# A change to a kernel

A Trainium2 kernel in raw Bass. Each change is traced through the code before it is run; then its result is given, and at the end why.

## The inputs

From the reference program:

~~~python
D_MODEL = 1024
BATCH = 1
SEQ = 256
DEPTH = 2
HG_HEADS = 4
HG_DK = 128
HG_DV = 128
HG_K = HG_HEADS * HG_DK
HG_V = HG_HEADS * HG_DV
HG_CHUNK = 64
SG_GROUPS = 4
SG_WIDTH = 512
SG_GROUP_DIM = SG_WIDTH // SG_GROUPS
SG_CHUNK = 128
D_FF = 2816
ALPHA = (2 * DEPTH) ** 0.25
BETA = (8 * DEPTH) ** -0.25
LN_EPS = 1e-5
RMS_EPS = 1e-6
D_IN = 2 * HG_K + 2 * HG_V + 2 * SG_WIDTH + 2 * D_MODEL
IN_SPLITS = (HG_K,
             2 * HG_K,
             2 * HG_K + HG_V,
             2 * HG_K + 2 * HG_V,
             2 * HG_K + 2 * HG_V + SG_WIDTH,
             2 * HG_K + 2 * HG_V + 2 * SG_WIDTH,
             2 * HG_K + 2 * HG_V + 2 * SG_WIDTH + D_MODEL)
D_MIX = D_MODEL
ATT_HEAD_DIM = 64
ATT_WIDTH = D_MIX // 2
ATT_HEADS = ATT_WIDTH // ATT_HEAD_DIM
DILATED_GROUPS = ((128, 1), (512, 4), (2048, 16))
ROPE_THETA = 500000.0
ROPE_DIM = ATT_HEAD_DIM // 4
MLSTM_WIDTH = D_MIX - ATT_WIDTH
MLSTM_HEADS = 4
MLSTM_HEAD_DIM = MLSTM_WIDTH // MLSTM_HEADS
def setup_inputs(seed=0):
    out = dict(first_inputs(seed))
    for name, value in second_inputs(seed + 1).items():
        if name != "x":
            out[name + "_2"] = value
    return out
def setup_inputs(seed=0):
    import zlib
    import numpy as np
    out = dict(_drawn_inputs(seed))
    spreads = {}
    factors = {'hg_norm_g': 22.792,
     'sg_ln_g': 31.261,
     'sg_ln_b': 30.067,
     'sg_bs': 3.69,
     'conv_b_2': 7.493}
    for name, (base, spread) in spreads.items():
        noise = np.random.default_rng([zlib.crc32(name.encode()), seed]).standard_normal(out[name].shape)
        drawn = base * np.exp(spread * noise) if base else spread * noise
        out[name] = __import__('jax').numpy.asarray(drawn.astype(out[name].dtype))
    for name, factor in factors.items():
        out[name] = (out[name] * factor).astype(out[name].dtype)
    return out
~~~

## The kernel

This version passes the check below. Parts that the changes do not touch are left out, as marked.

~~~python
from contextlib import ExitStack
import concourse.bass as bass
from concourse import mybir
ALU = mybir.AluOpType
ACT = mybir.ActivationFunctionType
F32 = mybir.dt.float32
F32R = mybir.dt.float32r
I32 = mybir.dt.int32
P = 128
T = 256
NT = T // P
D = 1024
KD = D // P
DEPTH = 2
D_FF = 2816
FB = 256
STEPS = D_FF // FB
RING = 6
UNIT = 1024
FFN_UNITS = 6 * STEPS
MIX1_UNITS = 60
MIX2_UNITS = 36
LAYER1_TURNS = (2 * FFN_UNITS + MIX1_UNITS) // RING
LAYER2_TURNS = (2 * FFN_UNITS + MIX2_UNITS) // RING
FFN_TURNS = FFN_UNITS // RING
# ... lines 26 to 29 left out
H = 4
# ... lines 31 to 36 left out
PER = dict(
    silu=1, gated=1, h_hi=1, h_lo=1,
    x_turned=4, xt_f32a=8, xt_f32v=8, xt_hi_a=2, xt_hi_v=2, xt_lo=3, xt_lo_p=1, tile0_out=1,
    ln_resid=2, ln_mean=2, ln_ss=2, ln_var=2, ln_rstd=2, ln_xhat=2, x_scaled=2, x_ready=2,
# ... lines 41 to 60 left out
def at(name, turn, which=None):
    return turn * PER[name] + (PER[name] if which is None else which)
def build(nc, A, out):
    ctx = ExitStack()
    with ctx:
        def sb(name, shape, dt=F32):
            return ctx.enter_context(nc.sbuf_tensor(name, shape, dt))
        S = {n: ctx.enter_context(nc.semaphore(n)) for n in PER}
        for n in ("hi_ready", "lo_ready", "weights_used", "x_in", "const_in", "rest_in", "ones_set", "tables_in",
# ... lines 70 to 76 left out
        xh = sb("xh", [P, NT, D])
        r = sb("r", [P, NT, D])
        xt32 = sb("xt32", [P, KD, T])
        xt_hi = sb("xt_hi", [P, KD, T], F32R)
        xt_lo = sb("xt_lo", [P, KD, T], F32R)
        hidden = sb("hidden", [P, 2, NT, FB])
        sil, h32 = hidden[:, 0], hidden[:, 1]
        h_hi = sb("h_hi", [P, NT, FB], F32R)
        h_lo = sb("h_lo", [P, NT, FB], F32R)
        rows = sb("rows", [P, 2, D])
        mt_hi = sb("mt_hi", [P, KD, T], F32R)
        mt_lo = sb("mt_lo", [P, KD, T], F32R)
        const = sb("const", [P, A["shape_constants"].shape[1]])
        sel = sb("sel", [2 * H, 2 * H, P])
# ... lines 91 to 100 left out
            scratch_at[0] += n
            assert scratch_at[0] <= 10240, scratch_at[0]
            return scratch[:, scratch_at[0] - n:scratch_at[0]]
        bank = ctx.enter_context(nc.psum_tensor("bank", [P, 8, 512], F32))
        acc = bank[:, 0:4, :].rearrange("p (t b) n -> p t (b n)", t=NT)
        turned = bank[:, 4:8, :].rearrange("p b (k t) -> p (b k) t", k=2)
# ... lines 107 to 112 stand in the diff
        fwd_mask = const[:, 1408:1664]
        bwd_mask = const[:, 1664:1920]
        cos = const[:, 1920:1936].rearrange("p (i r) -> p i r", i=NT)
        sin = const[:, 1936:1952].rearrange("p (i r) -> p i r", i=NT)
        t_rows = r[:, :, :].rearrange("p a b -> p (a b)")[:, 0:512].rearrange("p (a b) -> p a b", a=4)
        ln_tab = few(2 * 7 * KD).rearrange("p (g e k) -> p g e k", g=2, e=7)
# ... lines 119 to 150 left out
        ta = xh[:, :, :].rearrange("p i d -> p (i d)").rearrange("p (k t) -> p k t", k=KD)
# ... lines 152 to 169 left out
        aqk_t = xh[:, :, :].rearrange("p i d -> p (i d)").rearrange("p (k t) -> p k t", k=KD)
# ... lines 171 to 187 left out
        grow = xh[0:2 * H, :, :].rearrange("p i d -> p (i d)")[:, 0:8 * T].rearrange("p (a t) -> p a t", t=T)
        wg32 = part(KD * NG).rearrange("p (k g) -> p k g", k=KD)
        wg_hi, wg_lo = (m[:, 0, 0:KD * NG].rearrange("p (k g) -> p k g", k=KD) for m in (mt_hi, mt_lo))
        def f32(ap):
            return ap.bitcast(F32)
        def place(turn, c):
            return turn + c // RING, c % RING
        def load(sp, turn, c, src, k):
            t, s = place(turn, c)
            sp.wait_ge(S["lo_ready"], t * RING + (s + 1))
            sp.sem_inc(S["held"], 1)
            sp.dma_start(stage[:, s, :][:, 0:k * src.shape[-1]].rearrange("p (k c) -> p k c", k=k), src)\
              .then_inc(staged[s], 16)
        def split_hi(act, turn, cs, n=UNIT):
            for c in cs:
                t, s = place(turn, c)
                act.wait_ge(staged[s], t * 16 + 16)
                act.wait_ge(S["weights_used"], t * RING + (s + 1))
                act.activation(w_hi[:, s, 0:n], stage[:, s, 0:n], ACT.Copy).then_inc(S["hi_ready"], 1)
        def split_lo(dve, turn, cs, n=UNIT):
            for c in cs:
                t, s = place(turn, c)
                dve.wait_ge(S["hi_ready"], t * RING + (s + 1))
                dve.tensor_tensor(w_lo[:, s, 0:n], stage[:, s, 0:n], f32(w_hi[:, s, 0:n]), ALU.subtract)\
                   .then_inc(S["lo_ready"], 1)
        def used_after(turn, c):
            t, s = place(turn, c)
            return t * RING + (s + 1 + RING)
# ... lines 216 to 219 left out
        def by_feature(pe, o, hi, lo, m_hi, m_lo, first, last):
            pe.matmul(o, hi, m_hi, start=first, stop=False)
            pe.matmul(o, hi, m_lo, start=False, stop=False)
            return pe.matmul(o, lo, m_hi, start=False, stop=last)
        def by_token(pe, o, hi, lo, m_hi, m_lo, first, last):
            pe.matmul(o, m_hi, hi, start=first, stop=False)
            pe.matmul(o, m_hi, lo, start=False, stop=False)
            return pe.matmul(o, m_lo, hi, start=False, stop=last)
        def token_unit(pe, turn, c, m_hi, m_lo, o, first, last):
            hi, lo = unit(pe, turn, c)
            for i in range(NT):
                for b in range(2):
                    mm = by_token(pe, o[:, i, b * 512:(b + 1) * 512], hi[:, b * 512:(b + 1) * 512],
                                  lo[:, b * 512:(b + 1) * 512], m_hi[:, i * P:(i + 1) * P],
                                  m_lo[:, i * P:(i + 1) * P], first, last)
            mm.then_inc(S["weights_used"], 1)
        def token_units_by_tile(pe, turn, cs, parts, o, first, last):
            for i in range(NT):
                for n, c in enumerate(cs):
# ... lines 239 to 241 left out
                    hi, lo = w_hi[:, s, :], w_lo[:, s, :]
                    m_hi, m_lo = parts[n]
                    for b in range(2):
                        mm = by_token(pe, o[:, i, b * 512:(b + 1) * 512], hi[:, b * 512:(b + 1) * 512],
                                      lo[:, b * 512:(b + 1) * 512], m_hi[:, i * P:(i + 1) * P],
                                      m_lo[:, i * P:(i + 1) * P], first and n == 0, last and n == len(cs) - 1)
                    if i == NT - 1:
                        mm.then_inc(S["weights_used"], 1)
                    elif n == len(cs) - 1:
                        mm.then_inc(S["tile0_out"], 1)
        def feature_unit(pe, turn, c, nk, m_hi, m_lo, outs, k0, k1):
            hi, lo = unit(pe, turn, c)
            w = P * len(outs)
            hi = hi[:, 0:nk * w].rearrange("p (k c) -> p k c", k=nk)
            lo = lo[:, 0:nk * w].rearrange("p (k c) -> p k c", k=nk)
            for j, o in enumerate(outs):
                for k in range(nk):
                    mm = by_feature(pe, o, hi[:, k, j * P:(j + 1) * P], lo[:, k, j * P:(j + 1) * P],
                                    m_hi[:, k0 + k, :], m_lo[:, k0 + k, :], k0 + k == 0, k0 + k == k1 - 1)
            mm.then_inc(S["weights_used"], 1)
        def dve_hold(dve, sem, value):
            dve.wait_ge(sem, value)
            dve.sem_inc(S["held"], 1)
        def pe_hold(pe, sem, value):
            pe.wait_ge(sem, value)
            pe.sem_inc(S["held"], 1)
        def pool_hold(pool, sem, value):
            pool.wait_ge(sem, value)
            pool.sem_inc(S["held"], 1)
        def norm_done(n, which=None):
            return at("x_ready", n + 1, which)
        def xhat_done(n, which=None):
            return at("ln_xhat", n + 1, which)
        def sp_ffn(sp, turn, w13, w2):
            def load_gu(turn, i, cs):
                for n, c in enumerate(cs):
                    g, kh = n // 2, n % 2
                    src = w13[kh * 512:(kh + 1) * 512, bass.ds(g * D_FF + i * FB, FB)] if not isinstance(i, int) \
                        else w13[kh * 512:(kh + 1) * 512, g * D_FF + i * FB:g * D_FF + (i + 1) * FB]
# ... lines 281 to 285 left out
                    load(sp, turn, c, src.rearrange("p (k c) -> p k c", k=1), 1)
            load_gu(turn, 0, [0, 1, 2, 3])
            load_gu(turn, 1, [4, 5, 6, 7])
            with sp.Fori(1, STEPS - 1) as i:
                load_w2(turn + i, i - 1, [2, 3])
# ... lines 291 to 305 stand in the diff
                split_hi(act, turn + i, [4, 5, 6, 7])
                act_silu(act, turn + i, 1, step0 + i)
            split_hi(act, turn, [FFN_UNITS - 4, FFN_UNITS - 3])
# ... lines 309 to 326 stand in the diff
                split_lo(dve, turn + i, [4, 5, 6, 7])
                dve.wait_ge(S["h_lo"], step0 + i)
                dve_gate(dve, step0 + i + 1)
            split_lo(dve, turn, [FFN_UNITS - 4, FFN_UNITS - 3])
            dve_h(dve, step0 + (STEPS - 1))
# ... lines 332 to 353 stand in the diff
                pe.wait_ge(S["gated"], step0 + i)
                gate_up(turn + i, [-2, -1, 0, 1])
# ... lines 356 to 362 stand in the diff
                for k in range(KD):
                    mm = pe.transpose(turned_x[:, i, k, :], xh[:, i, k * P:(k + 1) * P], ident)
                    if k % 4 == 3:
                        mm.then_inc(S["x_turned"], 1)
        def dve_turn(dve, n, i, g, b):
# ... lines 368 to 374 left out
            dve.tensor_copy(xt_hi[:, 0:4, t], xt32[:, 0:4, t]).then_inc(S["xt_hi_v"], 1)
            dve.wait_ge(S["xt_hi_v"], at("xt_hi_v", n, i + 1))
            dve.tensor_tensor(xt_lo[:, 0:4, t], xt32[:, 0:4, t], f32(xt_hi[:, 0:4, t]), ALU.subtract)\
               .then_inc(S["xt_lo"], 1)
            if i == NT - 1:
                dve.wait_ge(S["xt_hi_a"], at("xt_hi_a", n, i + 1))
                dve.tensor_tensor(xt_lo[:, 4:8, t], xt32[:, 4:8, t], f32(xt_hi[:, 4:8, t]), ALU.subtract)\
                   .then_inc(S["xt_lo"], 1)
        def pool_turn(pool, n):
            pool.wait_ge(S["xt_hi_a"], at("xt_hi_a", n, 1))
            pool.tensor_tensor(xt_lo[:, 4:8, 0:P], xt32[:, 4:8, 0:P], f32(xt_hi[:, 4:8, 0:P]), ALU.subtract)\
                .then_inc(S["xt_lo_p"], 1)
        def act_turn(act, n, i, g, b):
            t = slice(i * P, (i + 1) * P)
            act.wait_ge(S["x_turned"], at("x_turned", n, 2 * i + 2))
            for k in range(4, 8):
                act.activation(xt32[:, k, t], turned_x[:, i, k, :], ACT.Identity, scale=g[:, k:k + 1],
                               bias=0.0 if b is None else b[:, k:k + 1]).then_inc(S["xt_f32a"], 1)
            act.wait_ge(S["xt_f32a"], at("xt_f32a", n, 4 * i + 4))
            act.activation(xt_hi[:, 4:8, t], xt32[:, 4:8, t], ACT.Copy).then_inc(S["xt_hi_a"], 1)
# ... lines 395 to 397 left out
        def dve_layer_norm(dve, n, turn, out_at, gb):
            def residual(i):
                if i == 0:
                    dve.wait_ge(S["tile0_out"], at("tile0_out", n))
                    dve.wait_ge(S["x_ready"], norm_done(n - 1))
                else:
                    dve.wait_ge(S["weights_used"], out_at)
                dve.scalar_tensor_tensor(r[:, i, :], x[:, i, :], 2 * ALPHA, acc[:, i, :], ALU.mult, ALU.add,
# ... lines 406 to 413 left out
            def normalise(i):
                dve.wait_ge(S["ln_rstd"], at("ln_rstd", n, i + 1))
                dve.tensor_scalar(xh[:, i, :], r[:, i, :], mean[:, i:i + 1], rstd[:, i:i + 1], ALU.add,
                                  ALU.mult).then_inc(S["ln_xhat"], 1)
# ... lines 418 to 426 left out
        def act_layer_norm(act, n):
            for i in range(NT):
                act.wait_ge(S["ln_mean"], at("ln_mean", n, i + 1))
                act.activation(xh[:, i, :], r[:, i, :], ACT.Square, bias=mean[:, i:i + 1],
# ... lines 431 to 436 left out
        def pool_residual(pool, n):
            pool_hold(pool, S["rows"], at("rows", n))
            for i in range(NT):
                pool.wait_ge(S["ln_xhat"], xhat_done(n, i + 1))
                pool.tensor_tensor(x[:, i, :], xh[:, i, :], rows[:, 0, :], ALU.mult).then_inc(S["x_scaled"], 1)
            for i in range(NT):
                pool.wait_ge(S["x_scaled"], at("x_scaled", n, i + 1))
                pool.tensor_tensor(x[:, i, :], x[:, i, :], rows[:, 1, :], ALU.add).then_inc(S["x_ready"], 1)
# ... lines 445 to 465 left out
        def pe_mix1(pe, L, turn, xt):
# ... lines 467 to 469 left out
            pe.wait_ge(S["xt_lo_p"], at("xt_lo_p", xt))
            pe.wait_ge(S["xt_lo"], at("xt_lo", xt))
# ... lines 472 to 495 left out
            for j in range(8):
                if j == 0:
                    pe.wait_ge(S["hg_q"], at("hg_q", L))
                feature_unit(pe, turn, 16 + j, KD, xt_hi, xt_lo, [turned[:, j, :]], 0, KD)
                scores(j, LEVELS[j])
            scores(8, P)
            for k in range(KD):
                if k == 0:
                    pe.wait_ge(S["hg_sel"], at("hg_sel", L))
                token_unit(pe, turn, 24 + k, xt_hi[:, k, :], xt_lo[:, k, :], acc, k == 0, k == KD - 1)
                if k == 2:
                    pe.wait_ge(S["za_out"], at("za_out", L))
                    for h in range(H):
                        c = slice(h * P, (h + 1) * P)
                        pe.matmul(bank[:, 4, c], sc[:, 2 * h, :], zi[:, 0, c], start=True, stop=True)
                        pe.matmul(bank[:, 5, c], sc[:, 2 * h + 1, :], zi[:, 1, c], start=True, stop=False)
                        mm = pe.matmul(bank[:, 5, c], scx[:, h, :], zi[:, 0, c], start=False, stop=True)
                    mm.then_inc(S["hg_o"], 1)
                if k == 4:
                    pe.wait_ge(S["ws_in"], at("ws_in", L))
                    for g in range(H):
                        mm = pe.transpose(bank[:, 6, g * P:(g + 1) * P], ws_nat[:, g, :], ident)
                    mm.then_inc(S["ws_turned"], 1)
            for j in range(8):
# ... lines 520 to 522 left out
                feature_unit(pe, turn, 32 + j, KD, xt_hi, xt_lo, [turned[:, j, :]], 0, KD)
# ... lines 524 to 544 left out
            for j in range(8):
                feature_unit(pe, turn, 40 + j, 4, mt_hi, mt_lo, [turned[:, j, :]], 0, 4)
            pe.wait_ge(S["ub_lo"], at("ub_lo", L))
            for j in range(4):
                feature_unit(pe, turn, 48 + j, 4, mt_hi[:, 4:8, :], mt_lo[:, 4:8, :],
                             [low8[:, 2 * j, :], low8[:, 2 * j + 1, :]], 0, 4)
            pe.wait_ge(S["yb"], at("yb", L))
            for k in range(KD - 2):
                if k % 4 == 0:
                    pe.wait_ge(S["y_lo"], at("y_lo", L, k // 4 + 1))
                token_unit(pe, turn, 52 + k, xt_hi[:, k, :], xt_lo[:, k, :], acc, k == 0, False)
            token_units_by_tile(pe, turn, [58, 59], [(xt_hi[:, k, :], xt_lo[:, k, :]) for k in (6, 7)],
                                acc, False, True)
        SEL_AFTER = [1, 2, 3, 4, 5, 6, 8, 9, 10]
        def act_mix1(act, L, turn):
            split_hi(act, turn, range(4, 10))
            act.wait_ge(S["weights_used"], used_after(turn, 3))
            act.activation(sig_f, turned[:, 0:4, :], ACT.Sigmoid).then_inc(S["hg_sig"], 1)
            act.activation(ks, turned[:, 0:4, :], ACT.Sigmoid, scale=-1.0).then_inc(S["hg_sig"], 1)
            split_hi(act, turn, range(10, 14))
            act.wait_ge(S["weights_used"], used_after(turn, 7))
            act.activation(q, turned[:, 4:8, :], ACT.Copy).then_inc(S["hg_q"], 1)
            split_hi(act, turn, range(14, 22))
            act.wait_ge(S["weights_used"], used_after(turn, 15))
            act.activation(zi, acc[:, :, 0:512], ACT.Copy).then_inc(S["zg_out"], 1)
            act.activation(gz, acc[:, :, 512:1024], ACT.Silu).then_inc(S["zg_out"], 1)
            split_hi(act, turn, range(22, 30))
            act.wait_ge(S["weights_used"], used_after(turn, 23))
            act.wait_ge(S["x_ready"], norm_done(3 * L))
            act.activation(ta, turned, ACT.Tanh, scale=0.5).then_inc(S["za_out"], 1)
            split_hi(act, turn, range(30, 33))
            act.wait_ge(S["hg_o"], at("hg_o", L))
            for h in range(H):
                for i in range(NT):
                    n = 2 * h + i
                    act.activation(sq_junk[:, n * P:(n + 1) * P], bank[:, 4 + i, h * P:(h + 1) * P], ACT.Square,
                                   accum_out=ss[:, i * H + h:i * H + h + 1]).then_inc(S["o_ss"], 1)
            split_hi(act, turn, range(33, 35))
            act.wait_ge(S["ws_turned"], at("ws_turned", L))
            act.activation(ws_t, bank[:, 6, :].rearrange("p (g t) -> p g t", g=H), ACT.Copy).then_inc(S["ws_out"], 1)
            split_hi(act, turn, range(35, 38))
            act.wait_ge(S["weights_used"], used_after(turn, 31))
            act.activation(v_, acc[:, :, 512:1024], ACT.Gelu_apprx_tanh).then_inc(S["zuv_out"], 1)
            act.activation(u_, acc[:, :, 0:512], ACT.Gelu_apprx_tanh).then_inc(S["zuv_out"], 1)
            split_hi(act, turn, range(38, 40))
            split_hi(act, turn, range(40, 42), 512)
            act.wait_ge(S["o_turned"], at("o_turned", L))
            act.activation(mt_hi[:, 0:4, :], low8[:, 4:8, :], ACT.Copy).then_inc(S["o_hi"], 1)
            split_hi(act, turn, range(42, 46), 512)
            act.wait_ge(S["weights_used"], used_after(turn, 39))
            act.activation(tb, turned, ACT.Tanh, scale=0.5).then_inc(S["zb_out"], 1)
            act.wait_ge(S["ub_turned"], at("ub_turned", L))
            act.activation(mt_hi[:, 4:8, :], low8[:, 4:8, :], ACT.Copy).then_inc(S["ub_hi"], 1)
            split_hi(act, turn, range(46, 48), 512)
            split_hi(act, turn, range(48, 56))
            for a in range(2):
                act.wait_ge(S["y_sum"], at("y_sum", L, a + 1))
                act.activation(xt_hi[:, 4 * a:4 * a + 4, :], y32[:, 4 * a:4 * a + 4, :], ACT.Copy)\
                   .then_inc(S["y_hi"], 1)
# ... lines 604 to 609 stand in the diff
                dve.tensor_scalar(sig_f[:, h, :], sig_f[:, h, :], om_now[:, h:h + 1], lb_now[:, h:h + 1],
                                  ALU.mult, ALU.add).then_inc(S["hg_fk"], 1)
            for h in range(H):
                dve.tensor_scalar(ks[:, h, :], ks[:, h, :], om_now[:, h:h + 1], None, ALU.mult)\
                   .then_inc(S["hg_fk"], 1)
            split_lo(dve, turn, range(10, 14))
# ... lines 616 to 618 left out
            split_lo(dve, turn, range(14, 22))
# ... lines 620 to 631 left out
            for n in range(9):
                size = LEVELS[n] if n < 8 else P
                o = bank[:, 2 * (n % 2):2 * (n % 2) + 2, :].rearrange("p b (c t) -> p (b c) t", c=4)
# ... lines 635 to 664 left out
                if n < 8:
                    split_lo(dve, turn, [22 + n])
            split_lo(dve, turn, range(30, 33))
            dve.wait_ge(S["o_ss"], at("o_ss", L))
            dve.tensor_scalar(var[:, 0:8], ss[:, 0:8], 1.0 / P, RMS_EPS, ALU.mult, ALU.add).then_inc(S["o_var"], 1)
            split_lo(dve, turn, range(33, 34))
            dve.wait_ge(S["o_rstd"], at("o_rstd", L))
            ogv = og.rearrange("p i (h v) -> p i h v", h=H)
            for_o = bank[:, 4:6, :].rearrange("p i (h v) -> p (i h) v", h=H)
# ... lines 674 to 678 left out
            split_lo(dve, turn, range(34, 38))
# ... lines 680 to 687 left out
            split_lo(dve, turn, range(38, 39))
            dve.wait_ge(S["v_rstd"], at("v_rstd", L))
            for i in range(NT):
                dve.tensor_scalar(v_[:, i, :], v_[:, i, :], mv_[:, i, 0:1], rstd[:, i:i + 1], ALU.subtract,
# ... lines 692 to 698 left out
            split_lo(dve, turn, range(39, 40))
            split_lo(dve, turn, range(40, 42), 512)
            dve.wait_ge(S["o_hi"], at("o_hi", L))
            dve.tensor_tensor(mt_lo[:, 0:4, :], low8[:, 4:8, :], f32(mt_hi[:, 0:4, :]), ALU.subtract)\
               .then_inc(S["o_lo"], 1)
            split_lo(dve, turn, range(42, 44), 512)
# ... lines 705 to 710 left out
            split_lo(dve, turn, range(44, 46), 512)
            dve.wait_ge(S["ub_hi"], at("ub_hi", L))
            dve.tensor_tensor(mt_lo[:, 4:8, :], low8[:, 4:8, :], f32(mt_hi[:, 4:8, :]), ALU.subtract)\
               .then_inc(S["ub_lo"], 1)
            split_lo(dve, turn, range(46, 48), 512)
            split_lo(dve, turn, range(48, 54))
            dve.wait_ge(S["weights_used"], used_after(turn, 47))
# ... lines 718 to 721 left out
            for a in range(2):
                c = slice(4 * a, 4 * a + 4)
                dve.wait_ge(S["weights_used"], used_after(turn, 49 + 2 * a))
# ... lines 725 to 755 left out
        def act_pre(act, n, before, i):
            act.wait_ge(S["x_ready"], norm_done(before, i + 1))
# ... lines 758 to 778 left out
        def act_post(act, n, i, out_at):
            if i == 0:
                act.wait_ge(S["tile0_out"], at("tile0_out", n + 3 * DEPTH))
            else:
                act.wait_ge(S["weights_used"], out_at)
# ... lines 784 to 788 left out
        def dve_post_scale(dve, n, i, factor, out_at):
# ... lines 790 to 792 left out
            else:
                dve.wait_ge(S["weights_used"], out_at)
            for b in (1, 0):
# ... lines 796 to 798 left out
                dve.tensor_tensor(r[:, i, c], acc[:, i, c], rows[:, 0, c], ALU.mult).then_inc(S["post_scaled"], 1)
# ... lines 800 to 805 left out
        def dve_post_add(dve, n, i):
            dve.wait_ge(S["post_scaled"], at("post_scaled", n, 2 * i + 2))
            dve.wait_ge(S["post_rstd"], at("post_rstd", n, i + 1))
            dve.scalar_tensor_tensor(x[:, i, :], r[:, i, :], rstd[:, i:i + 1], x[:, i, :], ALU.mult, ALU.add)\
               .then_inc(S["x_ready"], 1)
# ... lines 811 to 837 left out
        def load_post_row(pool, L, j):
            pool.dma_start(rows[:, 0, :], A["norm_gain_2"][bass.ds(L, 1), j, :].rearrange("a n -> (a n)")
# ... lines 840 to 851 left out
        g_bank = bank[:, 0, 0:2 * NG].rearrange("p (i g) -> p i g", i=NT)
        m_s = bank[:, 0, :].rearrange("p (s t) -> p s t", s=NT)
        m_bc = bank[:, 1, :].rearrange("p (d t) -> p d t", d=2)
# ... lines 855 to 858 left out
        def pe_mix2(pe, L, turn, xt):
            def gates(i):
                if i == 0:
                    pe.wait_ge(S["wg_lo"], at("wg_lo", L))
                for k in range(KD):
                    mm = by_token(pe, g_bank[:, i, :], wg_hi[:, k, :], wg_lo[:, k, :],
                                  xt_hi[:, k, i * P:(i + 1) * P], xt_lo[:, k, i * P:(i + 1) * P],
                                  k == 0, k == KD - 1)
                mm.then_inc(S["gates"], 1)
            for i in range(NT):
                pe.wait_ge(S["xt_lo_p"], at("xt_lo_p", xt))
                pe.wait_ge(S["xt_lo"], at("xt_lo", xt, 2 * i + 1))
                gates(i)
            for j in range(8):
                feature_unit(pe, turn, j, KD, xt_hi, xt_lo, [turned[:, j, :]], 0, KD)
                if j == 3:
                    pe.wait_ge(S["g_logf"], at("g_logf", L))
                    for m, src in enumerate((g_i, g_lf)):
                        for i in range(NT):
                            mm = pe.transpose(bank[0:8, 1, m * T + i * P:m * T + (i + 1) * P], src[:, i, :], ident)
                    mm.then_inc(S["g_turned"], 1)
            for k in range(KD):
                if k == 0:
                    pe.wait_ge(S["g_rows"], at("g_rows", L))
                token_unit(pe, turn, 8 + k, xt_hi[:, k, :], xt_lo[:, k, :], acc, k == 0, k == KD - 1)
                if k == 4:
                    pe.wait_ge(S["mqk_out"], at("mqk_out", L))
                    pe_hold(pe, S["g_nm"], at("g_nm", L))
                    for m, which in enumerate((GA, GNM)):
                        for d in range(2):
                            for i in range(NT):
                                at_ = ((m * 2 + d) * 2 + i) * 8
                                mm = pe.transpose(bank[:, 4, at_:at_ + 8], grow[:, which[d], i * P:(i + 1) * P],
                                                  ident[0:8, 0:8])
# ... lines 893 to 898 stand in the diff
                    pe_hold(pe, S["m_p"], at("m_p", L, 4 * h))
                for s in range(NT):
                    pe.matmul(m_s[:, s, :], conv_y[:, 4 + h, s * P:(s + 1) * P], conv_y[:, h, :],
                              start=True, stop=True)
                for d in range(2):
                    mm = pe.matmul(m_bc[:, d, :], sel[:, d * H + h, :], grow[:, GNEG[d], :], start=True, stop=True)
                mm.then_inc(S["m_scores"], 1)
            def m_out(h):
                for d in range(2):
# ... lines 908 to 912 left out
                    for i in range(NT):
                        o = bank[:, 2 + d, i * 129:(i + 1) * 129]
# ... lines 915 to 920 left out
            for k in range(KD):
                if k == 0:
                    pe.wait_ge(S["g_cols"], at("g_cols", L))
                token_unit(pe, turn, 16 + k, xt_hi[:, k, :], xt_lo[:, k, :],
                           bank[:, 4:8, :].rearrange("p (t b) n -> p t (b n)", t=NT), k == 0, k == KD - 1)
# ... lines 926 to 930 left out
            for k in range(4):
                hi, lo = unit(pe, turn, 24 + k)
                for i in range(NT):
                    for kk in range(2):
                        kt = 2 * k + kk
                        mm = by_token(pe, bank[:, i, :], hi[:, kk * 512:(kk + 1) * 512],
                                      lo[:, kk * 512:(kk + 1) * 512], xt_hi[:, kt, i * P:(i + 1) * P],
                                      xt_lo[:, kt, i * P:(i + 1) * P], kt == 0, kt == KD - 1)
                mm.then_inc(S["weights_used"], 1)
# ... lines 940 to 944 left out
            def a_scores(h):
# ... lines 946 to 951 left out
                for i in range(NT):
                    mm = pe.matmul(bank[:, 4 + h % 2, i * T:(i + 1) * T],
# ... lines 954 to 956 left out
            def a_turn(h):
# ... lines 958 to 960 left out
                for j in range(NT):
                    for i in range(NT):
                        mm = pe.transpose(bank[:, 6 + h % 2, j * T + i * P:j * T + (i + 1) * P],
                                          a_p[:, h % 2, i, j * P:(j + 1) * P], ident)
                mm.then_inc(S["a_p_turned"], 1)
            def a_values(h):
                pe.wait_ge(S["a_p_out"], at("a_p_out", L, h + 1))
                for i in range(NT):
                    for j in range(NT):
                        mm = pe.matmul(bank[:, 2 + i, h * DH:(h + 1) * DH], a_pt[:, h % 2, j, i * P:(i + 1) * P],
# ... lines 971 to 986 left out
            for k in range(KD - 2):
                if k % 4 == 0:
                    pe.wait_ge(S["m_lo"], at("m_lo", L, k // 4 + 1))
                token_unit(pe, turn, 28 + k, xt_hi[:, k, :], xt_lo[:, k, :], acc, k == 0, False)
            token_units_by_tile(pe, turn, [34, 35], [(xt_hi[:, k, :], xt_lo[:, k, :]) for k in (6, 7)],
                                acc, False, True)
# ... lines 993 to 995 left out
        def act_mix2(act, L, turn):
            act.wait_ge(S["wg_in"], at("wg_in", L))
            act.activation(wg_hi[:, :, :], wg32[:, :, :], ACT.Copy).then_inc(S["wg_hi"], 1)
            split_hi(act, turn, range(4, 6))
# ... lines 1000 to 1004 left out
            act.wait_ge(S["weights_used"], used_after(turn, 7))
            act.activation(xp[:, :, 2:2 + T], turned, ACT.Copy).then_inc(S["mqk_out"], 1)
# ... lines 1007 to 1010 left out
            act.wait_ge(S["weights_used"], used_after(turn, 15))
            act.activation(va[:, :, :, 0:P], acc[:, :, 0:512].rearrange("p i (h e) -> p i h e", h=H), ACT.Copy)\
               .then_inc(S["mo_out"], 1)
            act.activation(gm, acc[:, :, 512:1024], ACT.Tanh, scale=0.5).then_inc(S["mo_out"], 1)
# ... lines 1015 to 1030 left out
            act.wait_ge(S["weights_used"], used_after(turn, 23))
# ... lines 1032 to 1034 left out
            act.wait_ge(S["weights_used"], used_after(turn, 27))
            act.activation(av, bank[:, 0:2, :], ACT.Copy).then_inc(S["av_out"], 1)
            act.wait_ge(S["a_turned"], at("a_turned", L))
            act.activation(aqk_t, turned, ACT.Copy).then_inc(S["a_t_out"], 1)
            for h in range(AH + 1):
# ... lines 1040 to 1047 left out
                if h >= 1:
# ... lines 1049 to 1051 left out
                    act.activation(a_pt[:, (h - 1) % 2], bank[:, 6 + (h - 1) % 2, :]
                                   .rearrange("p (j i) -> p j i", j=NT), ACT.Copy).then_inc(S["a_p_out"], 1)
# ... lines 1054 to 1058 left out
        def dve_mix2(dve, L, turn):
            dve.wait_ge(S["wg_hi"], at("wg_hi", L))
            dve.tensor_tensor(wg_lo[:, :, :], wg32[:, :, :], f32(wg_hi[:, :, :]), ALU.subtract).then_inc(S["wg_lo"], 1)
# ... lines 1062 to 1076 left out
            dve.tensor_tensor(g_lf, g_lf, g_n, ALU.subtract).then_inc(S["g_logf"], 1)
            split_lo(dve, turn, range(6, 10))
            dve.wait_ge(S["g_turned"], at("g_turned", L))
            dve.tensor_copy(grow[:, 0:2, :], bank[0:8, 1, :].rearrange("p (m t) -> p m t", m=2)).then_inc(S["g_rows"], 1)
# ... lines 1081 to 1178 left out
            for i in range(NT):
# ... lines 1180 to 1188 left out
                dve.tensor_tensor(t1, ra, rb, ALU.subtract).then_inc(S["rot"], 1)
                dve.tensor_tensor(t2, rc, rd, ALU.add).then_inc(S["rot"], 1)
                n += 2
            split_lo(dve, turn, range(30, 34))
            for h in range(AH):
                for i in range(NT):
# ... lines 1195 to 1197 left out
                    dve.tensor_tensor_reduce(a_s[:, h % 2, i, :], bank[:, 4 + h % 2, i * T:(i + 1) * T],
# ... lines 1199 to 1205 left out
            for i in range(NT):
                ins = dve.tensor_tensor(a_out[:, i, :].rearrange("p (h c) -> p h c", h=AH),
                                        bank[:, 2 + i, :].rearrange("p (h c) -> p h c", h=AH),
                                        a_rs[:, :, i:i + 1].broadcast_to([P, AH, DH]), ALU.mult)
            ins.then_inc(S["a_out"], 1)
            for a in range(2):
                dve.wait_ge(S["m_hi"], at("m_hi", L, a + 1))
                dve.tensor_tensor(xt_lo[:, 4 * a:4 * a + 4, :], turned[:, 4 * a:4 * a + 4, :],
                                  f32(xt_hi[:, 4 * a:4 * a + 4, :]), ALU.subtract).then_inc(S["m_lo"], 1)
            split_lo(dve, turn, range(34, 36))
        def pool_mix2(pool, L):
            pool.dma_start(rows[:, 1, 0:512], A["mlstm_norm_gain_2"][bass.ds(L, 1), :].rearrange("a n -> (a n)")
                           .partition_broadcast(P)).then_inc(S["mixrows2"], 16)
            pool.dma_start(rows[:, 1, 512:512 + NG], A["gate_bias_2"][bass.ds(L, 1), :, :]
# ... lines 1220 to 1239 left out
        def _(sp):
            sp.dma_start(const[:, 0:P], A["shape_constants"][:, 0:P]).then_inc(S["const_in"], 16)
            for i in range(NT):
                sp.dma_start(xh[:, i, :], A["x"][0, i * P:(i + 1) * P, :]).then_inc(S["x_in"], 16)
            with sp.Fori(0, DEPTH) as L:
                t_ffn1, t_mix, t_ffn2 = turns1(L)
                sp_ffn(sp, t_ffn1, of_layer(A["ffn1_w13"], L), of_layer(A["ffn1_w2"], L))
                sp_mix1(sp, t_mix, of_layer(A["w_in"], L), of_layer(A["w_branch_a"], L),
                        of_layer(A["w_branch_b"], L), of_layer(A["w_out"], L))
                sp_ffn(sp, t_ffn2, of_layer(A["ffn2_w13"], L), of_layer(A["ffn2_w2"], L))
            with sp.Fori(0, DEPTH) as L:
                t_ffn1, t_mix, t_ffn2 = turns2(L)
                sp_ffn(sp, t_ffn1, of_half(A["ffn_w_in_2"], L, 0), of_half(A["ffn_w_out_2"], L, 0))
                sp_mix2(sp, t_mix, of_layer(A["mix_w_in_2"], L), of_layer(A["mix_w_out_2"], L))
                sp_ffn(sp, t_ffn2, of_half(A["ffn_w_in_2"], L, 1), of_half(A["ffn_w_out_2"], L, 1))
            for i in range(NT):
                sp.wait_ge(S["x_ready"], norm_done(6 * DEPTH - 1, i + 1))
                sp.dma_start(out[0, i * P:(i + 1) * P, :], x[:, i, :]).then_inc(S["x_out"], 16)
# ... lines 1258 to 1271 stand in the diff
                load_ln_rows(pool, L, 0)
                pool_turn(pool, 3 * L)
                pool_layer_norm(pool, 3 * L)
                pool_turn(pool, 3 * L + 1)
                pool_residual(pool, 3 * L)
# ... lines 1277 to 1281 left out
                pool_hold(pool, S["x_ready"], norm_done(3 * L + 1))
# ... lines 1283 to 1285 left out
            with pool.Fori(0, DEPTH) as L:
                pool_hold(pool, S["x_ready"], norm_done(3 * L + 5))
# ... lines 1288 to 1291 left out
                pool.dma_start(wg32[:, :, :], A["mix_w_in_2"][bass.ds(L, 1), :, 3584:3600]
                               .rearrange("l (k p) c -> p (l k) c", p=P)).then_inc(S["wg_in"], 16)
                pool_post_pre(pool, 3 * L)
                pool_hold(pool, S["x_ready"], norm_done(3 * L + 6))
# ... lines 1296 to 1298 left out
                pool_hold(pool, S["x_ready"], norm_done(3 * L + 7))
# ... lines 1300 to 1303 left out
        def _(act):
            tab = lambda name, pat: A[name].rearrange(pat, p=P)
            for dst, src in ((t_rows[0:48, 0, :], tab("ln_g", "l j (k p) -> (l j k) p")),
# ... lines 1307 to 1311 left out
                             (t_rows[88:96, 2, :], tab("conv_b_2", "l (k p) -> l k p")[1]),
                             (t_rows[0:8, 3, :], tab("sg_bs", "l g p -> (l g) p")),
                             (t_rows[8:16, 3, :], tab("hg_lb", "l (k p) -> (l k) p"))):
                act.dma_start(dst, src).then_inc(S["tables_in"], 16)
            act.wait_ge(S["lb_step"], 3)
# ... lines 1317 to 1325 stand in the diff
                act_turn_both(act, 3 * L + 1, *ln_cols(1))
                act_mix1(act, L, t_mix)
                split_hi(act, t_ffn2, range(4))
                act_layer_norm(act, 3 * L + 1)
                act_turn_both(act, 3 * L + 2, *ln_cols(2))
                act_ffn(act, t_ffn2, L * 2 * STEPS + STEPS)
# ... lines 1332 to 1342 stand in the diff
                act_mix2(act, L, t_mix)
                split_hi(act, t_ffn2, range(4))
                act_post_pre(act, 3 * L + 1, 3 * L + 7, used_after(t_mix, MIX2_UNITS - 1), gain_now[:, 4, :])
                act_ffn(act, t_ffn2, L * 2 * STEPS + (2 * DEPTH + 1) * STEPS)
                for i in range(NT):
                    act_post(act, 3 * L + 2, i, used_after(t_ffn2, FFN_UNITS - 1))
# ... lines 1349 to 1354 stand in the diff
                    (ln_tab[:, 0, 1:7, :], c[0][:, 0:48]), (ln_tab[:, 1, 1:7, :], c[0][:, 48:96]),
                    (gain_tab, c[1][:, 0:96]), (conv_tab, c[2][:, 0:96]),
                    (sgb_tab, c[3][:, 0:8]), (lbr_tab, c[3][:, 8:16]))):
                pat = {3: "p (a k) -> p a k", 4: "p (l j k) -> p l j k"}[len(dst.shape)]
                src = src.rearrange(pat, k=dst.shape[-1]) if len(dst.shape) == 3 else \
                    src.rearrange(pat, k=dst.shape[-1], j=dst.shape[-2])
# ... lines 1361 to 1365 left out
            for l in range(2):
                dve.tensor_tensor(lb_tmp[:, 1 + l, :], lbr_tab[:, l, :], mx, ALU.subtract).then_inc(S["lb_step"], 1)
# ... lines 1368 to 1371 left out
            dve.wait_ge(S["lb_step"], 5)
            dve.tensor_tensor(lb_tab[:, 1, :], e[:, 1, :], mx, ALU.mult).then_inc(S["lb_step"], 1)
            dve.memset(lb_tab[:, 0, :], 0.0).then_inc(S["lb_step"], 1)
            dve.wait_ge(S["lb_step"], 7)
            dve.tensor_scalar(om_tab, lb_tab, -1.0, 1.0, ALU.mult, ALU.add).then_inc(S["lb_step"], 1)
# ... lines 1377 to 1397 stand in the diff
                dve_mix1(dve, L, t_mix)
                split_lo(dve, t_ffn2, range(4))
                dve_layer_norm(dve, 3 * L + 1, 3 * L + 2, used_after(t_mix, MIX1_UNITS - 1), ln_cols(2))
                dve_ffn(dve, t_ffn2, L * 2 * STEPS + STEPS)
                dve_layer_norm(dve, 3 * L + 2, None, used_after(t_ffn2, FFN_UNITS - 1), None)
            with dve.Fori(0, DEPTH) as L:
                t_ffn1, t_mix, t_ffn2 = turns2(L)
# ... lines 1405 to 1413 stand in the diff
                dve_mix2(dve, L, t_mix)
                split_lo(dve, t_ffn2, range(4))
                dve_post_pre(dve, 3 * L + 1, 1.0, used_after(t_mix, MIX2_UNITS - 1), gain_now[:, 4, :])
                dve_ffn(dve, t_ffn2, L * 2 * STEPS + (2 * DEPTH + 1) * STEPS)
                for i in range(NT):
                    dve_post_scale(dve, 3 * L + 2, i, 0.5, used_after(t_ffn2, FFN_UNITS - 1))
                    dve_post_add(dve, 3 * L + 2, i)
        @block.tensor
        def _(pe):
            pe.sem_inc(S["weights_used"], RING)
            pe.wait_ge(S["const_in"], 16)
            pe.wait_ge(S["tables_in"], 16 * 9)
            for j in range(3):
                pe.transpose(bank[:, 0, j * P:j * P + 96], t_rows[0:96, j, :], ident[0:96, 0:96])
            pe.transpose(bank[:, 0, 3 * P:3 * P + 16], t_rows[0:16, 3, :], ident[0:16, 0:16])\
              .then_inc(S["tables_turned"], 1)
            with pe.Fori(0, DEPTH) as L:
                t_ffn1, t_mix, t_ffn2 = turns1(L)
                pe_turn(pe, S["ln_xhat"], lambda i: xhat_done(3 * L - 1, i + 1))
                pe_ffn(pe, t_ffn1, L * 2 * STEPS, 3 * L)
                pe_turn(pe, S["ln_xhat"], lambda i: xhat_done(3 * L, i + 1))
                pe_mix1(pe, L, t_mix, 3 * L + 1)
                pe_turn(pe, S["ln_xhat"], lambda i: xhat_done(3 * L + 1, i + 1))
                pe_ffn(pe, t_ffn2, L * 2 * STEPS + STEPS, 3 * L + 2)
            with pe.Fori(0, DEPTH) as L:
                t_ffn1, t_mix, t_ffn2 = turns2(L)
                pe_turn(pe, S["pre_xhat"], lambda i: at("pre_xhat", 3 * L, i + 1))
                pe_ffn(pe, t_ffn1, L * 2 * STEPS + 2 * DEPTH * STEPS, 3 * L + 6)
# ... lines 1442 to 1444 left out
                pe_ffn(pe, t_ffn2, L * 2 * STEPS + (2 * DEPTH + 1) * STEPS, 3 * L + 8)
def shape_constants():
# ... lines 1447 to 1465 left out
    turn = [f(ang).reshape(NT, P, ROT).transpose(1, 0, 2).reshape(P, NT * ROT) for f in (np.cos, np.sin)]
# ... lines 1467 to 1475 left out
def kernel(**inputs):
# ... lines 1477 to 1482 left out
    arrays["shape_constants"], arrays["row_selectors"] = shape_constants()
# ... lines 1484 to 1489 left out
~~~

## The check

Each version is built for the chip and then run in the instruction-level simulator with its race detector on. The run must end, and the outputs must be finite and agree with the reference within bounds. A version can fail by a data race, a semaphore race, a deadlock, NaN or inf, wrong values, a read of memory that it has not written, or a refusal by the build. The simulator fills memory that was never written with NaN and refuses most reads of bytes that still belong to an earlier tile.

## Change 1, to the kernel above

~~~diff
--- before.py
+++ after.py
@@ -107,6 +107,7 @@
         turned_x = bank[:, 4:8, :].rearrange("p (i b) (k t) -> p i (b k) t", i=NT, k=4)
         low8 = bank[:, 0:4, :].rearrange("p b (k t) -> p (b k) t", k=2)
         gu = bank[:, 4:6, :].rearrange("p j (g t) -> p j g t", g=2)
+        gu0 = bank[:, 6:8, :].rearrange("p j (g t) -> p j g t", g=2)
         ident = const[:, 0:128]
         hg_mask = const[:, 128:128 + 6 * 128].rearrange("p (l t) -> p l t", l=6)
         at_mask = const[:, 896:896 + 512].rearrange("p (i j) -> p i j", i=NT)
@@ -291,15 +292,16 @@
                 load_gu(turn + i, i + 1, [4, 5, 6, 7])
             load_w2(turn, STEPS - 2, [FFN_UNITS - 4, FFN_UNITS - 3])
             load_w2(turn, STEPS - 1, [FFN_UNITS - 2, FFN_UNITS - 1])
-        def act_silu(act, turn, c, n):
+        def act_silu(act, turn, c, n, gu=gu):
             act.wait_ge(S["weights_used"], used_after(turn, c))
             act.activation(sil[:, :, :], gu[:, :, 0, :], ACT.Silu).then_inc(S["silu"], 1)
-        def act_h(act, n):
+        last_hi, last_lo = mt_hi[:, 0:NT, :], mt_lo[:, 0:NT, :]
+        def act_h(act, n, hi=h_hi[:, :, :]):
             act.wait_ge(S["gated"], n)
-            act.activation(h_hi[:, :, :], h32[:, :, :], ACT.Copy).then_inc(S["h_hi"], 1)
+            act.activation(hi, h32[:, :, :], ACT.Copy).then_inc(S["h_hi"], 1)
         def act_ffn(act, turn, step0):
             split_hi(act, turn, [4, 5, 6, 7])
-            act_silu(act, turn, 3, step0)
+            act_silu(act, turn, 3, step0, gu0)
             with act.Fori(1, STEPS - 1) as i:
                 split_hi(act, turn + i, [2, 3])
                 act_h(act, step0 + i)
@@ -309,18 +311,17 @@
             act_h(act, step0 + (STEPS - 1))
             split_hi(act, turn, [FFN_UNITS - 2, FFN_UNITS - 1])
             act_silu(act, turn, FFN_UNITS - 5, step0 + (STEPS - 1))
-            act.wait_ge(S["weights_used"], used_after(turn, FFN_UNITS - 3))
-            act_h(act, step0 + STEPS)
-        def dve_gate(dve, n):
+            act_h(act, step0 + STEPS, last_hi)
+        def dve_gate(dve, n, gu=gu):
             dve.wait_ge(S["silu"], n)
             dve.tensor_tensor(h32[:, :, :], sil[:, :, :], gu[:, :, 1, :], ALU.mult).then_inc(S["gated"], 1)
-        def dve_h(dve, n):
+        def dve_h(dve, n, hi=h_hi[:, :, :], lo=h_lo[:, :, :]):
             dve.wait_ge(S["h_hi"], n)
-            dve.tensor_tensor(h_lo[:, :, :], h32[:, :, :], f32(h_hi[:, :, :]), ALU.subtract)\
+            dve.tensor_tensor(lo, h32[:, :, :], f32(hi), ALU.subtract)\
                .then_inc(S["h_lo"], 1)
         def dve_ffn(dve, turn, step0):
             split_lo(dve, turn, [4, 5, 6, 7])
-            dve_gate(dve, step0 + 1)
+            dve_gate(dve, step0 + 1, gu0)
             with dve.Fori(1, STEPS - 1) as i:
                 split_lo(dve, turn + i, [2, 3])
                 dve_h(dve, step0 + i)
@@ -332,22 +333,23 @@
             split_lo(dve, turn, [FFN_UNITS - 2, FFN_UNITS - 1])
             dve.wait_ge(S["h_lo"], step0 + (STEPS - 1))
             dve_gate(dve, step0 + STEPS)
-            dve_h(dve, step0 + STEPS)
+            dve_h(dve, step0 + STEPS, last_hi, last_lo)
         def pe_ffn(pe, turn, step0, xt):
-            outs = [[gu[:, j, g, :] for j in range(2)] for g in range(2)]
             def gate_up(turn, cs, first=False):
+                o = gu0 if first else gu
                 for n, c in enumerate(cs):
                     g, kh = n // 2, n % 2
                     if first and g == 0:
-                        pe.wait_ge(S["xt_lo_p"], at("xt_lo_p", xt))
+                        if kh == 0:
+                            pe.wait_ge(S["xt_f32a"], at("xt_f32a", xt))
+                            pe.wait_ge(S["xt_lo_p"], at("xt_lo_p", xt))
                         pe.wait_ge(S["xt_lo"], at("xt_lo", xt, 2 + kh))
-                    feature_unit(pe, turn, c, 4, xt_hi, xt_lo, outs[g], 4 * kh, KD)
+                    feature_unit(pe, turn, c, 4, xt_hi, xt_lo, [o[:, j, g, :] for j in range(2)], 4 * kh, KD)
             def down(turn, cs, n, first):
                 pe.wait_ge(S["h_lo"], n)
                 for j, c in enumerate(cs):
                     token_unit(pe, turn, c, h_hi[:, j, :], h_lo[:, j, :], acc, first and j == 0, False)
             gate_up(turn, [0, 1, 2, 3], True)
-            pe.wait_ge(S["gated"], step0 + 1)
             gate_up(turn, [4, 5, 6, 7])
             down(turn, [8, 9], step0 + 1, True)
             with pe.Fori(2, STEPS) as i:
@@ -356,7 +358,7 @@
                 down(turn + i, [2, 3], step0 + i, False)
             pe.wait_ge(S["h_lo"], step0 + STEPS)
             token_units_by_tile(pe, turn, [FFN_UNITS - 2, FFN_UNITS - 1],
-                                [(h_hi[:, j, :], h_lo[:, j, :]) for j in range(2)], acc, False, True)
+                                [(last_hi[:, j, :], last_lo[:, j, :]) for j in range(2)], acc, False, True)
         def pe_turn(pe, ready, ready_at):
             for i in range(NT):
                 pe.wait_ge(ready, ready_at(i))
@@ -604,6 +606,7 @@
             split_hi(act, turn, range(56, 60))
         def dve_mix1(dve, L, turn):
             split_lo(dve, turn, range(4, 10))
+            dve.wait_ge(S["rest_in"], 16 * 2)
             dve.wait_ge(S["now1"], at("now1", L))
             dve.wait_ge(S["hg_sig"], at("hg_sig", L))
             for h in range(H):
@@ -893,6 +896,7 @@
                     mm.then_inc(S["g_cols_turned"], 1)
             def m_pair(h):
                 if h == 0:
+                    pe.wait_ge(S["rest_in"], 16 * 2)
                     pe.wait_ge(S["mo_out"], at("mo_out", L))
                     pe.wait_ge(S["k_scaled"], at("k_scaled", L))
                 else:
@@ -1258,14 +1262,16 @@
             sp.wait_ge(S["x_out"], 32)
         @block.gpsimd
         def _(pool):
-            for i in range(NT):
-                pool.dma_start(x[:, i, :], A["x"][0, i * P:(i + 1) * P, :]).then_inc(S["rest_in"], 16)
-            pool.dma_start(sel[:, :, :], A["row_selectors"]).then_inc(S["rest_in"], 16)
-            pool.dma_start(const[:, P:], A["shape_constants"][:, P:]).then_inc(S["rest_in"], 16)
             pool.memset(neg_half[:, :], -0.5).then_inc(S["ones_set"], 1)
             pool.memset(ones8[:, :], 1.0).then_inc(S["ones_set"], 1)
             pool.memset(ln_tab[:, 0, 0, :], 1.0).then_inc(S["ones_set"], 1)
             pool.memset(ln_tab[:, 1, 0, :], 0.0).then_inc(S["ones_set"], 1)
+            for i in range(NT):
+                pool.wait_ge(S["x_in"], 16 * NT)
+                pool.tensor_copy(x[:, i, :], xh[:, i, :]).then_inc(S["x_ready"], 1)
+            pool.wait_ge(S["hi_ready"], 6)
+            pool.dma_start(sel[:, :, :], A["row_selectors"]).then_inc(S["rest_in"], 16)
+            pool.dma_start(const[:, P:], A["shape_constants"][:, P:]).then_inc(S["rest_in"], 16)
             pool.wait_ge(S["ones_set"], 2)
             with pool.Fori(0, DEPTH) as L:
                 pool_hold(pool, S["x_ready"], norm_done(3 * L - 1))
@@ -1317,9 +1323,10 @@
             act.activation(lb_tmp[:, 3:5, :], lb_tmp[:, 1:3, :], ACT.Exp).then_inc(S["lb_exp"], 1)
             with act.Fori(0, DEPTH) as L:
                 t_ffn1, t_mix, t_ffn2 = turns1(L)
-                split_hi(act, t_ffn1, range(4))
+                split_hi(act, t_ffn1, range(2))
                 act.wait_ge(S["now1"], at("now1", L))
                 act_turn_both(act, 3 * L, *ln_cols(0))
+                split_hi(act, t_ffn1, range(2, 4))
                 act_ffn(act, t_ffn1, L * 2 * STEPS)
                 split_hi(act, t_mix, range(4))
                 act_layer_norm(act, 3 * L)
@@ -1332,11 +1339,12 @@
                 act_layer_norm(act, 3 * L + 2)
             with act.Fori(0, DEPTH) as L:
                 t_ffn1, t_mix, t_ffn2 = turns2(L)
-                split_hi(act, t_ffn1, range(4))
+                split_hi(act, t_ffn1, [0])
                 for i in range(NT):
                     act_pre(act, 3 * L, 3 * L + 5, i)
                 act.wait_ge(S["now2"], at("now2", L))
                 act_turn_both(act, 3 * L + 6, gain_now[:, 0, :], None)
+                split_hi(act, t_ffn1, range(1, 4))
                 act_ffn(act, t_ffn1, L * 2 * STEPS + 2 * DEPTH * STEPS)
                 split_hi(act, t_mix, range(4))
                 act_post_pre(act, 3 * L, 3 * L + 6, used_after(t_ffn1, FFN_UNITS - 1), gain_now[:, 2, :])
@@ -1349,6 +1357,8 @@
         @block.vector
         def _(dve):
             dve.sem_inc(S["lo_ready"], RING)
+            dve.wait_ge(S["x_in"], 16 * NT)
+            dve.sem_inc(S["ln_xhat"], NT)
             dve.wait_ge(S["tables_turned"], 1)
             c = [bank[:, 0, j * P:(j + 1) * P] for j in range(4)]
             for n, (dst, src) in enumerate((
@@ -1377,21 +1387,17 @@
             dve.wait_ge(S["lb_step"], 8)
             dve.wait_ge(S["ones_set"], 4)
             dve.wait_ge(S["const_in"], 16)
-            dve.wait_ge(S["x_in"], 16 * NT)
-            dve.wait_ge(S["tables_in"], 16 * 9)
-            dve.wait_ge(S["rest_in"], 16 * 4)
-            dve.sem_inc(S["ln_xhat"], NT)
-            dve.sem_inc(S["x_ready"], NT)
             with dve.Fori(0, DEPTH) as L:
                 t_ffn1, t_mix, t_ffn2 = turns1(L)
                 for g in range(2):
                     dve.tensor_copy(ln_now[:, g, :, :], ln_tab[:, g, bass.ds(3 * L, 3), :]).then_inc(S["now1"], 1)
                 for dst, src in ((sgb_now, sgb_tab), (lb_now, lb_tab), (om_now, om_tab)):
                     dve.tensor_copy(dst.unsqueeze(1), src[:, bass.ds(L, 1), :]).then_inc(S["now1"], 1)
-                split_lo(dve, t_ffn1, range(4))
+                split_lo(dve, t_ffn1, [0])
                 dve_hold(dve, S["now1"], at("now1", L))
                 for i in range(NT):
                     dve_turn(dve, 3 * L, i, *ln_cols(0))
+                split_lo(dve, t_ffn1, range(1, 4))
                 dve_ffn(dve, t_ffn1, L * 2 * STEPS)
                 split_lo(dve, t_mix, range(4))
                 dve_layer_norm(dve, 3 * L, 3 * L + 1, used_after(t_ffn1, FFN_UNITS - 1), ln_cols(1))
@@ -1405,9 +1411,10 @@
                 dve_hold(dve, S["x_ready"], norm_done(3 * L + 5))
                 for dst, src in ((gain_now, gain_tab), (conv_now, conv_tab)):
                     dve.tensor_copy(dst.unsqueeze(1), src[:, bass.ds(L, 1), :, :]).then_inc(S["now2"], 1)
-                split_lo(dve, t_ffn1, range(4))
+                split_lo(dve, t_ffn1, [0])
                 dve_hold(dve, S["now2"], at("now2", L))
                 dve_pre(dve, 3 * L, gain_now[:, 0, :])
+                split_lo(dve, t_ffn1, range(1, 4))
                 dve_ffn(dve, t_ffn1, L * 2 * STEPS + 2 * DEPTH * STEPS)
                 split_lo(dve, t_mix, range(4))
                 dve_post_pre(dve, 3 * L, 0.5, used_after(t_ffn1, FFN_UNITS - 1), gain_now[:, 2, :])
~~~

### Trace

1. The hunks in order.
- `gu0` names banks 6:8; `gu` stays banks 4:6; both lie inside `turned_x` (banks 4:8).
- `act_silu` takes a `gu` argument; `last_hi, last_lo` are `mt_hi[:, 0:2, :]`, `mt_lo[:, 0:2, :]`; the first silu reads `gu0`.
- `act_ffn` loses the wait on `used_after(turn, FFN_UNITS - 3)`; the last `act_h` and `dve_h` write `last_hi`, `last_lo`; the first `dve_gate` reads `gu0`.
- `pe_ffn`: the first `gate_up` writes `gu0` and waits on `xt_f32a`; the wait `gated >= step0 + 1` goes.
- The last down product reads `last_hi`, `last_lo`.
- `dve_mix1` and `m_pair(0)` wait on `rest_in >= 32`.
- Pool: `x` is copied from `xh` with `x_ready` increments; two `rest_in` DMAs follow `hi_ready >= 6`.
- Act: the first four `split_hi` are divided around the turn (two hunks).
- Dve: `x_in` wait and `ln_xhat` increment move to the top; the waits on `tables_in`, `rest_in` and the `x_ready` increment go; `split_lo` is divided (two hunks).

2. Operands. `last_hi` is [128, 2, 256] F32R, the shape of `h_hi` (FB = T = 256). `pool.tensor_copy` goes SBUF to SBUF in F32. `gu0[:, j, g, :]` is 256 columns within bank 6 + j. No tensor is allocated, so the build sees no growth.

3. Is `gu0` written while the turn still reads banks 6, 7? `turned_x[:, 1, k]` is bank 6 for k 0..3, bank 7 for k 4..7. `act_turn` reads k 4..7 and increments `xt_f32a` each time; for xt = 0 the new wait is `xt_f32a >= 8`, all eight reads. Dve's `xt_lo` increments run: 1 (tile 0), 2 (tile 1, k 0:4), 3 (tile 1, k 4:8). The wait `at("xt_lo", 0, 2)` = 2 follows the copy out of `xt32[:, 0:4, t]` for tile 1. Dve's own reads of bank 6 (lines 368 to 374) are left out. The printed waits hold the first matmul until both readers are done.

4. Removed `gated >= step0 + 1`. Units 4..7 write banks 4, 5 while silu and gate read banks 6, 7: different banks. Banks 4, 5 last held tile 0 of the turn, covered by `xt_f32a >= 8` and `xt_lo >= 2`. At i = 2, `pe.wait_ge(S["gated"], step0 + i)` = 2 frees banks 4, 5 for units 10..13; at i = 10 the value is 10 for units 58..61. The next `pe_turn` writes 6, 7 only after a norm that follows the whole FFN.

5. Removed act wait on unit 63. It kept the last `act_h` from overwriting `h_hi` while `down(turn + 10, [2, 3])` (units 62, 63) reads it; the write now lands in `mt_hi`. Who read `mt_hi`, `mt_lo` earlier? Pe in mix1 units 40..51, in `gates` (`wg_hi`) and in the last down product of an FFN before; dve in the `o_lo`, `ub_lo`, `wg_lo` subtractions and in the last `dve_h` of such an FFN. The last `act_h` waits `gated >= step0 + 11`, behind a silu that waits on unit 61 of this FFN. The Trainium skill page "TensorE: Matmul & The Clock Gate" states matmuls end in program order, so the earlier pe reads are complete; pe had waited on `ub_lo` and `wg_lo` before using those results.

6. Who writes `mt_hi` after the last down product reads it? In `act_mix1`, `mt_hi[:, 0:4, :]` follows `weights_used >= used_after(turn, 31)` of the mix. In `act_mix2`, the `wg_hi` write follows `act_post_pre`, which receives `used_after(t_ffn1, FFN_UNITS - 1)` as `out_at`; `act_post` waits on `out_at` for i = 1. `wg_lo` waits on `wg_hi`. In the other direction, the first `h_hi` write of the next FFN waits on `gated`, hence on unit 3 of that FFN, later than unit 63.

7. Deadlock in the divided splits? First trip: sp loads units 0..5 on the initial `lo_ready` of 6. Act splits units 0, 1 (`hi_ready` 2), waits `now1`. Dve issues the `now1` copies, splits unit 0 (`hi_ready >= 1`), turns; its wait on `xt_hi_a` is met by `act_turn_both`, which needs only `x_turned`. Pe's turn needs `ln_xhat >= 1, 2`, given after `x_in >= 32`. Act then splits 2..5, needing `weights_used >= 6`, the initial value: `hi_ready` reaches 6. Pool issues both DMAs and runs `pool_turn(pool, 0)`, giving `xt_lo_p`, which pe's first unit needs. Unit 6 needs unit 0 used, but nothing pool waits for depends on unit 6. In the second loop dve splits unit 0 only before `dve_pre`, matching act's `[0]`. The chain completes.

8. `x_ready` and `rest_in` counts. Pool gives 2 increments; `norm_done(-1)` = 0·2 + 2 = 2, as before. `rest_in` now totals 32 and both waits ask the full total. Act overwrites `xh` in `act_layer_norm` after `ln_mean`, behind `residual(0)` with `x_ready >= 2`, so pool's copy has finished reading. Pe's `x_turned` wait chain covers its reads of `xh`.

9. Removed `tables_in >= 144` on dve: `tables_turned >= 1` implies it, as pe waits on it before the transposes. `t_rows` in `r` is overwritten in `residual`, after that wait.

10. Does the early `ln_xhat` let pe collide with dve's table copies? Dve reads bank 0 while pe's turn writes banks 4..7. Pe first writes bank 0 in `down(turn, [8, 9], 1, True)` after `h_lo >= 1`, from dve, long after `lb_step` and `now1`. Dve's waits on those copies (lines 1361 to 1365) are left out.

11. Readers of `const[:, P:]` and `sel`. Before, dve's single wait on `rest_in` covered everyone through `ln_xhat`. Now dve waits at the start of `dve_mix1`, before its mask reads and before the later rotary and mLSTM mask reads. Pe waits before `sel` in `m_pair(0)`. Could pe read the new part of `const` in `pe_mix1` before dve's wait? Unit 10 onwards needs `split_lo(range(10, 14))`, issued by dve after the wait; `scores` begins after unit 16. The DMA into `const[:, P:]` overlaps pe's reads of `ident`, columns 0:128, disjoint bytes. Pool's mix code (lines 725 to 755, 1277 to 1281) is left out.

12. `pool.wait_ge(S["ones_set"], 2)` now comes after the four memsets and the copies; the four increments come from one engine and dve still waits for 4. The wait `hi_ready >= 6` is met only by act's sixth copy, a single incrementer.

13. Weighing. No printed line shows an unordered access, a count mismatch or a cycle. The riskiest new access is the first matmul into `gu0` over the bank act reads in the turn, closed by `pe.wait_ge(S["xt_f32a"], at("xt_f32a", xt))`; next is the late `const` DMA, closed by `dve.wait_ge(S["rest_in"], 16 * 2)`. Residual risk lies in left-out readers of `const` and in the reuse of `mt_hi`. The version is expected to pass.

Verdict before the run: it passes the check (chance of passing: 72 in 100).

### Result

The version passed the check.

## Why change 1 passed

A near version deadlocked:

~~~text
DeadlockException: Deadlock detected!
simulate(): machine quiescent with 5 timeline(s) still parked — deadlock:
  Core 0: PL waits for ACT, ACT waits for DVE, DVE waits for PL.
  The program has branches, so an instruction said to be still to come may never run.
  Core 0: PL is stuck at I-1777 (DMACopy, kernel.py:1269): hi_ready (Sem235) is 2 and must be >= 6. ACT I-2095 (Activation, kernel.py:207) adds 1 on each pass of its loop, and ACT is stuck in that loop at I-10867; 167 more instructions would add to it.
[cut]
~~~

From that version to this one:

~~~diff
--- before.py
+++ after.py
@@ -1263,4 +1263,8 @@
         @block.gpsimd
         def _(pool):
+            pool.memset(neg_half[:, :], -0.5).then_inc(S["ones_set"], 1)
+            pool.memset(ones8[:, :], 1.0).then_inc(S["ones_set"], 1)
+            pool.memset(ln_tab[:, 0, 0, :], 1.0).then_inc(S["ones_set"], 1)
+            pool.memset(ln_tab[:, 1, 0, :], 0.0).then_inc(S["ones_set"], 1)
             for i in range(NT):
                 pool.wait_ge(S["x_in"], 16 * NT)
@@ -1269,8 +1273,4 @@
             pool.dma_start(sel[:, :, :], A["row_selectors"]).then_inc(S["rest_in"], 16)
             pool.dma_start(const[:, P:], A["shape_constants"][:, P:]).then_inc(S["rest_in"], 16)
-            pool.memset(neg_half[:, :], -0.5).then_inc(S["ones_set"], 1)
-            pool.memset(ones8[:, :], 1.0).then_inc(S["ones_set"], 1)
-            pool.memset(ln_tab[:, 0, 0, :], 1.0).then_inc(S["ones_set"], 1)
-            pool.memset(ln_tab[:, 1, 0, :], 0.0).then_inc(S["ones_set"], 1)
             pool.wait_ge(S["ones_set"], 2)
             with pool.Fori(0, DEPTH) as L:
~~~

The tightest place is the new `pool.wait_ge(S["hi_ready"], 6)`, which holds GpSimd until act has split six weight units. The rule comes from the code, and the message confirms it: whatever act needs from pool before its sixth `split_hi` must be issued ahead of that wait.

Act stops at `hi_ready` 2, after `split_hi(act, t_ffn1, range(2))`, and then waits on `now1` from dve before its turn. Dve issues the `now1` copies only after `dve.wait_ge(S["ones_set"], 4)`, and pool's four memsets give those four increments.

In the near version the memsets stood behind the `hi_ready` wait. The message shows the cycle "PL waits for ACT, ACT waits for DVE, DVE waits for PL", with pool stuck at I-1777 and `hi_ready` at 2. The printed part does not name the waits of act and dve; the printed code gives them: act's next wait at `hi_ready` 2 is `now1`, and dve cannot pass `ones_set` 4 without the memsets. That cycle is in the semaphore program itself and would hang a chip too.

This version issues the memsets first. Dve gets `ones_set` 4 and gives `now1`, act turns and splits units 2..5 on the initial `weights_used` of 6, `hi_ready` reaches 6, and pool goes on to the two `rest_in` DMAs and `pool_turn`. The pass is a simulator result; the chip is not run.

The trace in hindsight. Step 7 decided it: it walks `hi_ready` from 2 to 6 and finds no cycle. It lets dve issue the `now1` copies without naming `dve.wait_ge(S["ones_set"], 4)` before them; step 12 notes that wait and the memsets' place but does not tie them to the deadlock, and step 13 ranks `gu0` as riskiest.



Steps 3, 10 and 11 rested on left-out lines; step 6 on the unprinted body of `act_post_pre`, step 7 on that of `act_turn_both`. The pass settles, in the simulator only, the doubts about left-out readers of `const` and the reuse of `mt_hi`.

To carry over. When a change adds a wait early in one engine's stream, list every increment that engine issues after the wait and check that the awaited count does not depend on any of them through a third engine's start-up waits.
